# A change to a kernel

A Trainium2 kernel in Tile. Each change is traced through the code before it is run; then its result is given, and at the end why.

## The inputs

From the reference program:

~~~python
D_MODEL = 1024
BATCH = 1
SEQ = 512
DEPTH = 1
F32 = jnp.float32
EPS = 1e-6
MEM_LEN = 256
GRID_W = 64
CONV_W = 3
ML_HEADS = 4
ML_HEAD_DIM = 128
ML_WIDTH = ML_HEADS * ML_HEAD_DIM
ML_CHUNK = 64
NA_HEADS = 8
NA_HEAD_DIM = 64
NA_WIDTH = NA_HEADS * NA_HEAD_DIM
NA_WIN_ROWS_MAX = 8
NA_WIN_COLS = 16
XA_HEADS = 4
XA_HEAD_DIM = 128
XA_WIDTH = XA_HEADS * XA_HEAD_DIM
N_BRANCHES = 3
D_FF = 2816
IN_SPLITS = (ML_WIDTH, ML_WIDTH, ML_WIDTH, ML_WIDTH, 4 * ML_HEADS, 3 * NA_WIDTH, XA_WIDTH, N_BRANCHES * D_MODEL)
IN_WIDTH = sum(IN_SPLITS)
NEG_INIT = -1e30
kernel_name = "hybrid_mlstm_natten_memxattn_block"
_drawn_inputs = setup_inputs
def setup_inputs(seed: int = 0) -> dict:
    key = jax.random.key(seed)
    ks = jax.random.split(key, 24)
    def dense(k, shape, fan_in):
        return jax.random.normal(k, shape, F32) * (fan_in ** -0.5)
    def gain(k, shape):
        return 1.0 + 0.05 * jax.random.normal(k, shape, F32)
    def small(k, shape, scale):
        return scale * jax.random.normal(k, shape, F32)
    L = DEPTH
    return {
        "x": jax.random.normal(ks[0], (BATCH, SEQ, D_MODEL), F32),
        "mem": jax.random.normal(ks[1], (BATCH, MEM_LEN, D_MODEL), F32),
        "mix_norm_g": gain(ks[2], (L, D_MODEL)),
        "w_in": dense(ks[3], (L, D_MODEL, IN_WIDTH), D_MODEL),
        "b_ml_igate": small(ks[4], (L, 2, ML_HEADS), 0.1),
        "b_ml_fgate": jnp.linspace(3.0, 6.0, ML_HEADS, dtype=F32) + small(ks[5], (L, 2, ML_HEADS), 0.1),
        "w_ml_conv": dense(ks[6], (L, CONV_W, 2 * ML_WIDTH), CONV_W),
        "b_ml_conv": small(ks[7], (L, 2 * ML_WIDTH), 0.02),
        "ml_norm_g": gain(ks[8], (L, ML_WIDTH)),
        "na_rpb": small(ks[9], (L, NA_HEADS, 2 * NA_WIN_ROWS_MAX - 1, 2 * NA_WIN_COLS - 1), 0.1),
        "mem_norm_g": gain(ks[10], (L, D_MODEL)),
        "w_mem_kv": dense(ks[11], (L, D_MODEL, 2 * XA_WIDTH), D_MODEL),
        "b_merge_gate": small(ks[12], (L, N_BRANCHES * D_MODEL), 0.02),
        "w_br_ml": dense(ks[13], (L, ML_WIDTH, D_MODEL), ML_WIDTH),
        "w_br_na": dense(ks[14], (L, NA_WIDTH, D_MODEL), NA_WIDTH),
        "w_br_xa": dense(ks[15], (L, XA_WIDTH, D_MODEL), XA_WIDTH),
        "w_out": dense(ks[16], (L, D_MODEL, D_MODEL), D_MODEL),
        "ffn_norm_g": gain(ks[17], (L, D_MODEL)),
        "w_ffn_up": dense(ks[18], (L, D_MODEL, 2 * D_FF), D_MODEL),
        "w_ffn_conv": dense(ks[19], (L, CONV_W, D_FF), CONV_W),
        "b_ffn_conv": small(ks[20], (L, D_FF), 0.02),
        "w_ffn_down": dense(ks[21], (L, D_FF, D_MODEL), D_FF),
        "final_norm_g": gain(ks[22], (D_MODEL,)),
    }
def setup_inputs(seed=0):
    import zlib
    import numpy as np
    out = dict(_drawn_inputs(seed))
    spreads = {}
    factors = {'b_ml_igate': 36.913,
     'b_ml_conv': 8.0,
     'ml_norm_g': 14.486,
     'na_rpb': 26.037,
     'mem_norm_g': 8.0,
     'b_merge_gate': 8.0,
     'b_ffn_conv': 16.286,
     'ffn_norm_g': 4.592}
    for name, (base, spread) in spreads.items():
        noise = np.random.default_rng([zlib.crc32(name.encode()), seed]).standard_normal(out[name].shape)
        drawn = base * np.exp(spread * noise) if base else spread * noise
        out[name] = __import__('jax').numpy.asarray(drawn.astype(out[name].dtype))
    for name, factor in factors.items():
        out[name] = (out[name] * factor).astype(out[name].dtype)
    return out
~~~

## The kernel

This version passes the check below. Parts that the changes do not touch are left out, as marked.

~~~python
import math
from contextlib import ExitStack
import numpy as np
import concourse.bass as bass
import concourse.tile as tile
from concourse import mybir
from concourse.masks import make_identity
from concourse._compat import with_exitstack
F32 = mybir.dt.float32
F32R = mybir.dt.float32r
AF = mybir.ActivationFunctionType
ALU = mybir.AluOpType
AX = mybir.AxisListType
P = 128
S = 512
D = 1024
KT = D // P
NT = S // P
M = 256
DFF = 2816
FT = DFF // P
HF = FT // 2
LF = KT - 2
NU = 15
WARM = 13
RM, RB = 0.75, 1.4
RATE = (0.85, 1.05, 1.2)
EPS = 1e-6
NEG = -1e30
BW = 1088
HWD = 544
UNIT = 2064
ROWS, GW = 8, 64
CW = (0, 8, 24, 32)
C_ML = (128.0 ** -0.5) / 4.0
XSC = 128.0 ** -0.5
GK = math.sqrt(2.0 / math.pi) * 0.044715
GC = 1.0 / 0.044715
VEC = {}
_o = 0
for _n, _w in (("mix_g", 8), ("ffn_g", 8), ("mem_g", 8), ("fin_g", 8), ("mlw", 24), ("mlb", 8),
               ("mgb", 24), ("ffw", 66), ("ffb", 22), ("mlng", 4)):
    VEC[_n] = _o
    _o += _w
NVEC = _o
def block_list():
    L = []
    for i in range(4):
        L.append((("mlq", i), 1024))
    for f in range(4):
        L.append((("mlk", f), 1024))
    for c in range(4):
        n = 272 if c == 0 else 256
        for h in range(2):
            L.append((("tm", c, h), 4 * n))
    for n in ("xaq", "o", "memk", "memv", "naq", "nak"):
        for f in range(4):
            L.append(((n, f), 1024))
    for br in range(3):
        for fp in range(4):
            for f in (2 * fp, 2 * fp + 1) if br < 2 else range(8 if fp == 0 else 0):
                L.append((("g", br, f), 1024))
            L.append((("br", br, fp), 1024))
    for f in range(8):
        L.append((("out", f), 1024))
    for hh in range(2):
        for f in range(HF * hh, HF * (hh + 1)):
            L.append((("ua", f), 1024))
            L.append((("uu", f), 1024))
        for f in range(8 if hh == 0 else LF):
            if hh == 1 and f >= LF - 3:
                i = f - LF + 3
                L.append((("dnl", i), 256 * (4 if i < 2 else 3)))
            for i, n in ((0, 8), (1, 3)):
                L.append((("dn", hh, f, i), n * 128))
    return L
BLOCKS = block_list()
BINDEX = {}
_off = 0
for _i, (_k, _n) in enumerate(BLOCKS):
    BINDEX[_k] = (_i, _off, _n)
    _off += P * _n
WTOTAL = _off
BCOLS = {n: (lambda k: P) for n in ("mlk", "o", "xaq", "memk", "naq", "nak", "g", "out", "ua", "uu", "dn")}
BCOLS.update({n: (lambda k: 512) for n in ("mlq", "memv")})
BCOLS["tm"] = lambda k: 272 if k[1] == 0 else 256
BCOLS["br"] = lambda k: 256
BCOLS["dnl"] = lambda k: 256
@with_exitstack
def hybrid_block(ctx, tc, xT, memT, wflat, vecs, gbias, nabias, outa, outb):
    nc = tc.nc
    V, A, G, PE, SY = nc.vector, nc.scalar, nc.gpsimd, nc.tensor, nc.sync
    cp = ctx.enter_context(tc.tile_pool(name="cp", bufs=1))
    wp = ctx.enter_context(tc.tile_pool(name="wp", bufs=3))
    up = ctx.enter_context(tc.tile_pool(name="up", bufs=NU))
    sp = ctx.enter_context(tc.tile_pool(name="sp", bufs=7))
    tp = ctx.enter_context(tc.tile_pool(name="tp", bufs=2))
    mmp = ctx.enter_context(tc.tile_pool(name="mmp", bufs=4, space=bass.MemoryType.PSUM))
    atp = ctx.enter_context(tc.tile_pool(name="atp", bufs=4, space=bass.MemoryType.PSUM))
    dp = ctx.enter_context(tc.tile_pool(name="dp", bufs=1, space=bass.MemoryType.DRAM))
    uid = [0]
    def nm(s):
        uid[0] += 1
        return f"{s}_{uid[0]}"
    def unit(dt=F32):
        return up.tile([P, UNIT], dt, tag="unit", name=nm("u"))
    def scr(n=512):
        return sp.tile([P, 516], F32, tag="scr", name=nm("s"))[:, :n]
    def tiny(n):
        return tp.tile([P, 32], F32, tag="tiny", name=nm("y"), bufs=12)[:, :n]
    def mmps():
        return mmp.tile([P, 512], F32, tag="mm", name=nm("mm"))
    def atps():
        return atp.tile([P, 512], F32, tag="at", name=nm("at"))
    raws, split = {}, {}
    RAW_AHEAD, SPLIT_AHEAD = 3, 1
    st = {"raw": 0, "split": 0}
    def emit_raw(i):
        key, n = BLOCKS[i]
        _, off, _ = BINDEX[key]
        r = wp.tile([P, BW], F32, tag="raw", name=nm("wr"), bufs=3)
        src = wflat[off:off + P * n].rearrange("(p n) -> p n", p=P)
        raws[i] = r
        if i < 2:
            cuts = (0, P, n // 2, n) if i == 0 else (0, n // 2, n)
            return [(r[:, a:b], src[:, a:b]) for a, b in zip(cuts, cuts[1:])]
        SY.dma_start(r[:, :n], src)
    def halves(i):
        n, c = BLOCKS[i][1], BCOLS[BLOCKS[i][0][0]](BLOCKS[i][0])
        k = n // c
        k0 = k if n <= HWD else (k + 1) // 2
        return c, [(0, k0)] + ([(k0, k)] if k0 < k else [])
    lw = []
    def lastw(k, m):
        if not lw:
            lw.extend(unit(F32R) for _ in range(4))
        q = slice(k % 8 * 256, k % 8 * 256 + m)
        return lw[k // 8][:, q], lw[2 + k // 8][:, q]
    def emit_split(i):
        key, n = BLOCKS[i]
        r = raws.pop(i)
        c, hs = halves(i)
        split[i] = []
        for a, b in hs:
            m = (b - a) * c
            if key[0] == "dnl":
                h, l = lastw(4 * key[1] + a, m)
            else:
                h = wp.tile([P, HWD], F32R, tag="hi", name=nm("wh"), bufs=4)
                l = wp.tile([P, HWD], F32R, tag="lo", name=nm("wl"), bufs=4)
            for u, v in ((0, P), (P, m)) if i == 0 and a == 0 else ((0, m),):
                src = r[:, a * c + u:a * c + v]
                if i == 0 and a == u == 0:
                    V.tensor_copy(h[:, u:v], src)
                else:
                    A.activation(h[:, u:v], src, AF.Copy)
                V.tensor_tensor(l[:, u:v], src, h[:, u:v].bitcast(F32), op=ALU.subtract)
            for k in range(a, b):
                q = slice((k - a) * c, (k - a + 1) * c)
                split[i].append((h[:, q], l[:, q]))
    def weights(key):
        i, _, n = BINDEX[key]
        while st["raw"] <= min(i + RAW_AHEAD, len(BLOCKS) - 1):
            emit_raw(st["raw"])
            st["raw"] += 1
        while st["split"] <= min(i + SPLIT_AHEAD, len(BLOCKS) - 1):
            emit_split(st["split"])
            st["split"] += 1
        return split.pop(i)
    def mm3(ps, lh, ll, rh, rl, start, stop):
        PE.matmul(ps, lh, rh, start=start, stop=False)
        PE.matmul(ps, lh, rl, start=False, stop=False)
        st["mm"] = PE.matmul(ps, ll, rh, start=False, stop=stop).ins
    def split_act(h, l, src, scale=1.0):
        A.activation(h, src, AF.Copy, scale=scale)
        V.scalar_tensor_tensor(l, src, scale, h.bitcast(F32), op0=ALU.mult, op1=ALU.subtract)
    vec = cp.tile([P, NVEC], F32, name="vec")
    gb = cp.tile([P, 16], F32, name="gb")
    def vcol(name, i):
        o = VEC[name] + i
        return vec[:, o:o + 1]
    xk = []
    def load_x(k):
        if k < KT:
            t = scr()
            SY.dma_start(t, xT[:, k, :])
            xk.append(t)
    warm = cp.tile([P, 256], F32R, name="warm")
    V.memset(warm.bitcast(F32), 1.0)
    A.activation(cp.tile([P, 2], F32, name="first"), warm[:, :2].bitcast(F32), AF.Tanh)
    pw = atps()
    for _ in range(WARM):
        PE.matmul(pw[:, :256], warm[:, :P], warm, start=True, stop=True)
    A.dma_start(vec[:, :8], vecs[:, :8])
    w0, w1 = emit_raw(0), emit_raw(1)
    st["raw"] = 2
    load_x(0)
    SY.dma_start(*w0[0])
    SY.dma_start(*w0[1])
    load_x(1)
    SY.dma_start(*w0[2])
    load_x(2)
    SY.dma_start(*w1[0])
    load_x(3)
    SY.dma_start(*w1[1])
    SY.dma_start(vec[:, 8:], vecs[:, 8:])
    SY.dma_start(gb, gbias[0:16].partition_broadcast(P))
    ident = cp.tile([P, P], F32, name="ident")
    make_identity(nc, ident)
    ones = cp.tile([P, P], F32, name="ones")
    G.memset(ones, 1.0)
    onesr = cp.tile([P, P], F32R, name="onesr")
    G.memset(onesr.bitcast(F32), 1.0)
    nhalf = cp.tile([P, 16], F32, name="nhalf")
    G.memset(nhalf, -0.5)
    msk = []
    for d in range(2):
        sgn = 1 if d == 0 else -1
        m = cp.tile([P, P], F32, name=f"msk{d}")
        G.memset(m, 0.0)
        G.affine_select(out=m, in_=m, compare_op=ALU.is_ge, fill=NEG, base=0,
                        pattern=[[sgn, P]], channel_multiplier=-sgn)
        msk.append(m)
    pads = []
    for i in range(2):
        t = cp.tile([P, 514], F32, name=f"pad{i}")
        G.memset(t[:, 0:1], 0.0)
        G.memset(t[:, 513:514], 0.0)
        pads.append(t)
    mgbh = cp.tile([P, 24], F32, name="mgbh")
    V.tensor_scalar(mgbh, vec[:, VEC["mgb"]:VEC["mgb"] + 24], 0.5, None, op0=ALU.mult)
    ngh = cp.tile([P, 4], F32, name="ngh")
    V.tensor_scalar(ngh, vec[:, VEC["mlng"]:VEC["mlng"] + 4], 0.5, None, op0=ALU.mult)
    def rstd_cols(acc, ntok, tag, n=D):
        nt = ntok // P
        ps = atps()
        for t in range(nt):
            PE.matmul(ps[:, t:t + 1], acc[:, t * P:(t + 1) * P], ones[:, 0:1], start=True, stop=True)
        v = tiny(nt)
        V.tensor_scalar(v, ps[:, :nt], 1.0 / n, EPS, op0=ALU.mult, op1=ALU.add)
        col = cp.tile([P, nt], F32, name=f"rc_{tag}")
        G.tensor_tensor(col, v, nhalf[:, :nt], op=ALU.pow)
        return col
    def rstd_row(col, ntok, tag):
        nt = ntok // P
        ch, cl = tp.tile([P, 32], F32R, tag="tiny", name=nm("y"), bufs=12)[:, :nt], tiny(nt)
        A.activation(ch, col, AF.Copy)
        V.tensor_tensor(cl, col, ch.bitcast(F32), op=ALU.subtract)
        pb = atps()
        for n, c in enumerate((ch.bitcast(F32), cl)):
            dg = sp.tile([P, 516], F32R, tag="scr", name=nm("s"))[:, :ntok]
            for t in range(nt):
                V.tensor_scalar(dg[:, t * P:(t + 1) * P], ident, c[:, t:t + 1], None, op0=ALU.mult)
            PE.matmul(pb[:, :ntok], onesr, dg, start=n == 0, stop=n == 1)
        rb = cp.tile([P, ntok], F32, name=f"rb_{tag}", tag=f"rb{ntok}", bufs=2 if ntok == S else 1)
        A.activation(rb, pb[:, :ntok], AF.Copy)
        return rb
    hx = [unit(F32R) for _ in range(4)]
    XH = [hx[k // 4][:, (k % 4) * S:(k % 4 + 1) * S] for k in range(KT)]
    XL = [hx[2 + k // 4][:, (k % 4) * S:(k % 4 + 1) * S] for k in range(KT)]
    acc = cp.tile([P, S], F32, name="acc_x", tag="acc", bufs=1)
    ps_q = [mmps() for _ in range(4)]
    def x_part(k):
        split_act(XH[k], XL[k], xk[k], vcol("mix_g", k))
        if k > 0:
            x_square(k - 1)
        if k == KT - 1:
            x_square(k)
        load_x(k + 4)
    def x_square(k):
        if k == 0:
            A.activation(acc, xk[k], AF.Square)
        else:
            sq = scr()
            A.activation(sq, xk[k], AF.Square)
            G.tensor_tensor(acc, acc, sq, op=ALU.add)
    norm = []
    def proj(key, XHs, XLs, n=S, bank=None, at={}):
        ws = weights(key)
        ps = (bank or mmps)()
        for k in range(KT):
            mm3(ps[:, :n], ws[k][0], ws[k][1], XHs[k], XLs[k], k == 0, k == KT - 1)
            if k in at:
                at[k]()
        return ps
    x_part(0)
    done = 1
    for k in range(KT):
        if k % 2 == 0:
            ws = weights(("mlq", k // 2))
        while done < min(KT, k + 1 + (k > 2)):
            x_part(done)
            done += 1
        wh, wl = ws[k % 2]
        for f in range(4):
            fs = slice(f * P, (f + 1) * P)
            mm3(ps_q[f], wh[:, fs], wl[:, fs], XH[k], XL[k], k == 0, k == KT - 1)
    ps_k = [proj(("mlk", 0), XH, XL, bank=atps, at={1: lambda: norm.append(rstd_cols(acc, S, "x")),
                                                    7: lambda: norm.append(rstd_row(norm[0], S, "x"))})]
    rc, rb = norm
    ps_k.append(proj(("mlk", 1), XH, XL, bank=atps))
    rcc = cp.tile([P, NT], F32, name="rcc")
    V.tensor_scalar(rcc, rc, C_ML, None, op0=ALU.mult)
    npad = [0]
    def conv(ps, rbt, w, b, i, n):
        pad = pads[npad[0] % 2]
        npad[0] += 1
        V.tensor_tensor(pad[:, 1:513], ps, rbt, op=ALU.mult)
        t1 = scr()
        A.activation(t1, pad[:, 0:512], AF.Identity, scale=vcol(w, i), bias=vcol(b, i))
        V.scalar_tensor_tensor(t1, pad[:, 1:513], vcol(w, n + i), t1, op0=ALU.mult, op1=ALU.add)
        V.scalar_tensor_tensor(t1, pad[:, 2:514], vcol(w, 2 * n + i), t1, op0=ALU.mult, op1=ALU.add)
        return t1
    def silu2(dst, sl, c):
        th = scr()
        A.activation(th, c, AF.Tanh, scale=0.5)
        V.scalar_tensor_tensor(c, th, 1.0, c, op0=ALU.add, op1=ALU.mult)
        split_act(dst[0][:, sl], dst[1][:, sl], c)
    qT = [unit(F32R), unit(F32R)]
    kT = [unit(F32R), unit(F32R)]
    for f in range(4):
        silu2(qT, slice(f * S, (f + 1) * S), conv(ps_q[f], rb, "mlw", "mlb", f, 8))
    for f in range(4):
        ps = ps_k[f] if f < 2 else proj(("mlk", f), XH, XL)
        silu2(kT, slice(f * S, (f + 1) * S), conv(ps, rb, "mlw", "mlb", 4 + f, 8))
    mh_u, ml_u = unit(F32R), unit(F32R)
    MH = [mh_u[:, k * M:(k + 1) * M] for k in range(KT)]
    ML = [ml_u[:, k * M:(k + 1) * M] for k in range(KT)]
    macc = cp.tile([P, M], F32, name="acc_m")
    def mem_part(kp):
        t = scr()
        SY.dma_start(t.rearrange("p (k m) -> p k m", k=2), memT[:, 2 * kp:2 * kp + 2, :])
        sq = scr()
        A.activation(sq, t, AF.Square)
        for i in range(2):
            k = 2 * kp + i
            split_act(MH[k], ML[k], t[:, i * M:(i + 1) * M], vcol("mem_g", k))
            if k == 0:
                G.tensor_copy(macc, sq[:, :M])
            else:
                G.tensor_tensor(macc, macc, sq[:, i * M:(i + 1) * M], op=ALU.add)
    Gt = cp.tile([P, NT, 16], F32, name="Gt")
# ... lines 343 to 345 left out
    nav_d = dp.tile([S, 1024], F32R, name="nav_d")
    for c in range(4):
        n = 272 if c == 0 else 256
        pss = [(mmps if c % 2 else atps)() for _ in range(NT)]
        for h in range(2):
            ws = weights(("tm", c, h))
            for t in range(NT):
                tsl = slice(t * P, (t + 1) * P)
                for k in range(4):
                    kk = 4 * h + k
                    ps = pss[t][:, :n]
                    mm3(ps, XH[kk][:, tsl], XL[kk][:, tsl], ws[k][0], ws[k][1], kk == 0, kk == KT - 1)
        for t in range(NT):
            ps = pss[t]
            if c == 0:
                V.scalar_tensor_tensor(Gt[:, t, :], ps[:, :16], rc[:, t:t + 1], gb, op0=ALU.mult, op1=ALU.add)
            if c < 2:
                o = 16 if c == 0 else 0
                A.activation(va[:, t, 2 * c:2 * c + 2, 0:128],
                             ps[:, o:o + 256].rearrange("p (h c) -> p h c", h=2), AF.Copy, scale=rcc[:, t:t + 1])
            else:
                nv = sp.tile([P, 516], F32R, tag="scr", name=nm("nv"))[:, :512]
                nvv = nv.rearrange("p (q y d) -> p q y d", q=2, y=4)
                pv = ps[:, :256].rearrange("p (q e d) -> p q e d", q=2, e=2)
                A.activation(nvv[:, :, 0:4:3, :], pv, AF.Copy, scale=rc[:, t:t + 1])
                for q in range(2):
                    V.scalar_tensor_tensor(nvv[:, q, 1:3, :], pv[:, q], rc[:, t:t + 1], nvv[:, q, 0:4:3, :].bitcast(F32),
                                           op0=ALU.mult, op1=ALU.subtract)
                G.dma_start(nav_d[t * P:(t + 1) * P, (c - 2) * 512:(c - 1) * 512], nv)
    nav_v = nav_d.rearrange("(a r w) f -> a r w f", a=2, r=4)
    def load_vwin(hp):
        vw = unit(F32R)
        for b in range(4):
            for hf in range(2):
                i = 2 * b + hf
                for r in range(4):
                    G.dma_start(vw[r * 32:(r + 1) * 32, i * 256:(i + 1) * 256],
                                nav_v[hf, r, CW[b]:CW[b] + 32, hp * 256:(hp + 1) * 256])
        return vw
    ml = {}
    def ml_prep():
# ... lines 387 to 393 left out
        A.activation(e, af, AF.Exp, scale=-1.0)
        r = tiny(32)
        V.tensor_scalar(r, e, 2.0, None, op0=ALU.add)
        V.reciprocal(r, r)
        z = tiny(32)
        V.tensor_tensor(z, e, r, op=ALU.mult)
        z2 = tiny(32)
        V.tensor_tensor(z2, z, z, op=ALU.mult)
# ... lines 402 to 405 left out
        V.scalar_tensor_tensor(p, p, 1.0, z, op0=ALU.add, op1=ALU.mult)
        mn = tiny(32)
        V.tensor_scalar(mn, f, 0.0, None, op0=ALU.min)
        lf = cp.tile([P, 32], F32, name="lf")
        V.scalar_tensor_tensor(lf, p, -2.0, mn, op0=ALU.mult, op1=ALU.add)
        yield
        lfc = cp.tile([P, NT, 100], F32, name="lfc")
# ... lines 413 to 419 left out
        lr = scr()
        A.activation(lr[:36], pl[:36, :], AF.Copy)
        mr = scr()
        G.memset(mr[:100], 0.0)
        V.tensor_tensor_scan(mr[0:4, :], lr[0:4, :], pl[64:68, :], NEG, op0=ALU.add, op1=ALU.max)
        V.tensor_tensor_scan(mr[32:36, ::-1], lr[32:36, ::-1], pl[96:100, ::-1], NEG, op0=ALU.add, op1=ALU.max)
        on = tp.tile([P, 2 * M], F32, tag="nab", name=nm("on"))
# ... lines 427 to 430 left out
        cu = tp.tile([P, 2 * M], F32, tag="nab", name=nm("cu"))
        G.memset(cu[:36], 0.0)
        V.tensor_tensor_scan(cu[0:4, :], on[0:4, :], lr[0:4, :], 0.0, op0=ALU.mult, op1=ALU.add)
        V.tensor_tensor_scan(cu[32:36, ::-1], on[32:36, ::-1], lr[32:36, ::-1], 0.0, op0=ALU.mult, op1=ALU.add)
        A.activation(mr[64:100], cu[:36], AF.Copy)
        yield
        rr = scr()
        rd = dp.tile([2, 4, S], F32, name="rd")
        yield
        V.tensor_tensor(rr[:36], cu[:36], mr[:36], op=ALU.subtract)
        for d in range(2):
            G.dma_start(rd[d], rr[32 * d:32 * d + 4, :])
# ... lines 443 to 449 left out
        em = cp.tile([P, NT, 36], F32, name="em")
        A.activation(em, pmv[:, :, 0:36], AF.Exp, scale=-1.0)
        tot = cp.tile([P, 4, 2, 4], F32, name="tot")
        V.tensor_copy(tot.rearrange("p t d h -> p (t d h)"), pt[:, :32])
        bi = cp.tile([P, 2, 4, 4, 4], F32, name="bi")
        for d in range(2):
            V.tensor_tensor(bi[:, d, 0], gv[:, :, d, 0, :], pmv[:, :, 64 + 32 * d:68 + 32 * d], op=ALU.subtract)
            for k in range(1, 4):
                if d == 0:
# ... lines 459 to 462 left out
    def ml_all():
        yield from ml_prep()
        rd, em, bi = ml["rd"], ml["em"], ml["bi"]
        def load_R(h):
            R, rm = [], []
            for d in range(2):
                t = tp.tile([P, S], F32, tag="R", name=nm("R"), bufs=4)
                SY.dma_start(t, rd[d, h].partition_broadcast(P))
                R.append(t)
                t = tp.tile([P, S], F32, tag="R", name=nm("R"), bufs=4)
                G.tensor_tensor(t.rearrange("p (j c) -> p j c", j=4), R[d].rearrange("p (j c) -> p j c", j=4),
                                msk[d].unsqueeze(1).to_broadcast([P, 4, P]), op=ALU.add)
                rm.append(t)
            return R, rm
        def kq_part(h, kq, s):
            ps = atps()
            ks, qs = slice(h * S + s * P, h * S + (s + 1) * P), slice(h * S, (h + 1) * S)
            mm3(ps, kT[0][:, ks], kT[1][:, ks], qT[0][:, qs], qT[1][:, qs], True, True)
            A.activation(kq[:, s, :], ps, AF.Copy)
        def slots(J):
            return [(0, s) for s in range(J + 1)] + [(1, s) for s in range(J, NT)]
        def weights_J(h, J, R, rm, kq):
            js = slice(J * P, (J + 1) * P)
            E = tp.tile([P, 5, P], F32, tag="E", name=nm("E"))
            for i, (d, s) in enumerate(slots(J)):
                src = (rm if s == J else R)[d][:, js]
                A.activation(E[:, i, :], src, AF.Exp, bias=bi[:, d, abs(J - s), s, h:h + 1])
            V.tensor_tensor(E[:, 0:J + 1, :], E[:, 0:J + 1, :], kq[:, 0:J + 1, js], op=ALU.mult)
            V.tensor_tensor(E[:, J + 1:5, :], E[:, J + 1:5, :], kq[:, J:4, js], op=ALU.mult)
            return E
        def values_J(h, J, E, H, ss):
            js = slice(J * P, (J + 1) * P)
            ps = atps()
            pv = ps[:, :260].rearrange("p (d c) -> p d c", d=2)
            for d in range(2):
                lst = [(i, s) for i, (dd, s) in enumerate(slots(J)) if dd == d]
                for n, (i, s) in enumerate(lst):
                    PE.matmul(pv[:, d, 0:129], E[:, i, :], va[:, s, h, 0:129], start=n == 0, stop=n == len(lst) - 1)
            den = tiny(2)
            A.activation(den, pv[:, :, 128], AF.Abs)
            emv = em[:, J, :].rearrange("p (a b) -> p a b", b=4)
            V.tensor_tensor(den, den, emv[:, 0:9:8, h], op=ALU.max)
            V.reciprocal(den, den)
            A.activation(H[:, js], pv[:, 0, 0:128], AF.Copy, scale=den[:, 0:1])
            V.scalar_tensor_tensor(H[:, js], pv[:, 1, 0:128], den[:, 1:2], H[:, js], op0=ALU.mult, op1=ALU.add)
            sq = scr(128)
            A.activation(sq, H[:, js], AF.Square, accum_out=ss[:, J:J + 1])
        def normalise(H, ss):
            v = tiny(4)
            V.tensor_scalar(v, ss, 1.0 / 128.0, EPS, op0=ALU.mult, op1=ALU.add)
            rs = tiny(4)
            G.tensor_tensor(rs, v, nhalf[:, :4], op=ALU.pow)
            for J in range(NT):
                js = slice(J * P, (J + 1) * P)
                V.tensor_scalar(H[:, js], H[:, js], rs[:, J:J + 1], None, op0=ALU.mult)
        def emit_y(h, H):
            pt = atps()
            for J in range(NT):
                js = slice(J * P, (J + 1) * P)
                PE.transpose(pt[:, js], H[:, js], ident)
            y = scr()
            V.scalar_tensor_tensor(y, pt, ngh[:, h:h + 1], so[0][:, h * S:(h + 1) * S], op0=ALU.mult, op1=ALU.mult)
            hs = slice(h * S, (h + 1) * S)
            if not yml:
                yml.extend([unit(F32R), unit(F32R)])
            split_act(yml[0][:, hs], yml[1][:, hs], y)
        prev = None
        E = None
        R, rm = load_R(0)
        for h in range(4):
# ... lines 533 to 542 left out
            H = tp.tile([P, S], F32, tag="H", name=nm("H"), bufs=4)
            ss = tiny(4)
            E = weights_J(h, 0, R, rm, kq)
            yield
            for J in range(1, NT):
# ... lines 548 to 551 left out
                E = E2
# ... lines 553 to 561 left out
    def na_all(nq, nk, vw0, yh, yl):
        QZ = [[tp.tile([P, S], F32R, tag="H", name=nm("QZ"), bufs=4) for _ in range(2)] for _ in range(2)]
# ... lines 564 to 566 left out
        def prep(hp):
            qn = nq[:, hp * S:(hp + 1) * S]
            kn = nk[:, hp * S:(hp + 1) * S]
            QL = QZ[hp % 2]
            QS, KS = [], []
            for e in range(2):
                own, oth = slice(64 * e, 64 * e + 64), slice(64 - 64 * e, 128 - 64 * e)
                q2 = tp.tile([P, S], F32R, tag="R", name=nm("QS"), bufs=4)
                k2 = tp.tile([P, S], F32R, tag="R", name=nm("KS"), bufs=4)
                A.activation(q2[own], qn[own], AF.Copy)
                A.activation(k2[own], kn[own], AF.Copy)
                A.activation(q2[oth], qn[own], AF.Copy)
                V.tensor_tensor(k2[oth], kn[own], k2[own].bitcast(F32), op=ALU.subtract)
                V.tensor_tensor(QL[e][own], qn[own], q2[own].bitcast(F32), op=ALU.subtract)
                QS.append(q2)
                KS.append(k2.rearrange("p (r w) -> p r w", r=ROWS))
            return QS, KS, QL
        def bias_tile(i):
            bt = tp.tile([P, 2 * M], F32, tag="nab", name=nm("nab"))
            SY.dma_start(bt, nabias[i // 2, i % 2])
            return bt
        def scores(i, ops, bt):
            QS, KS, QL = ops
# ... lines 590 to 593 left out
            for j in range(2):
                b = 2 * bp + j
                bs = slice(b * P, (b + 1) * P)
                ks = KS[e][:, :, CW[b]:CW[b] + 32]
                PE.matmul(ps[:, j * M:(j + 1) * M], QS[e][:, bs], ks, start=True, stop=False)
                PE.matmul(ps[:, j * M:(j + 1) * M], QL[e][:, bs], ks, start=False, stop=True)
            smv = sm.rearrange("p (a b) -> p a b", a=2)
            for j in range(2):
                js = slice(j * M, (j + 1) * M)
                V.tensor_tensor_reduce(smv[:, j, :], ps[:, js], bt[:, js], 1.0, 2.0 * NEG, ALU.add, ALU.max,
                                       accum_out=mx[:, j:j + 1])
# ... lines 605 to 609 left out
            for j in range(2):
                A.activation(smv[:, j, :], smv[:, j, :], AF.Copy, scale=su[:, j:j + 1])
            return sm
        def transposes(i, sm):
# ... lines 614 to 617 left out
            for bl in range(2):
                w = tp.tile([P, 5, P], F32R, tag="E", name=nm("w")).rearrange("p a b -> p (a b)")
                wv = w[:, :512].rearrange("p (k x q) -> p k x q", k=2, x=2)
                src = pt[:, bl * 256:(bl + 1) * 256].rearrange("p (k q) -> p k q", k=2)
                A.activation(wv[:, :, 0, :], src, AF.Copy)
                V.tensor_tensor(wv[:, :, 1, :], src, wv[:, :, 0, :].bitcast(F32), op=ALU.subtract)
                pp.append(w)
            return pp
        def values(i, pp, vw):
            e, bp = (i // 2) % 2, i % 2
            py = atps()
            for bl in range(2):
                for hf in range(2):
                    c = (2 * (2 * bp + bl) + hf) * 256 + e * P
                    PE.matmul(py[:, bl * 256:(bl + 1) * 256], vw[:, c:c + P], pp[bl][:, hf * 256:(hf + 1) * 256],
                              start=hf == 0, stop=hf == 1)
            return py
        def store(i, py):
            h, bp = i // 2, i % 2
            e = h % 2
            hs, es, os = slice(h // 2 * S, (h // 2 + 1) * S), slice(64 * e, 64 * e + 64), slice(64 - 64 * e, 128 - 64 * e)
            pv = py.rearrange("p (b x q) -> p b x q", b=2, x=2)
            y = scr(256)
            yv = y.rearrange("p (b q) -> p b q", b=2)
            A.activation(yv[es], pv[os, :, 0, :], AF.Copy)
            V.tensor_tensor(yv[es], yv[es], pv[es, :, 1, :], op=ALU.add)
            V.tensor_tensor(yv[es], yv[es], pv[es, :, 0, :], op=ALU.add)
            bs = slice(2 * bp, 2 * bp + 2)
            y4 = y[es].rearrange("p (b r c) -> p b r c", b=2, r=ROWS)
            yhv = yh[es, hs].rearrange("p (r b c) -> p b r c", r=ROWS, b=4)[:, bs]
            ylv = yl[es, hs].rearrange("p (r b c) -> p b r c", r=ROWS, b=4)[:, bs]
            for b in range(2):
                A.activation(yhv[:, b], y4[:, b], AF.Copy)
                V.tensor_tensor(ylv[:, b], y4[:, b], yhv[:, b].bitcast(F32), op=ALU.subtract)
        n = 16
        ops = prep(0)
# ... lines 654 to 673 left out
    def xa_all(xq, mk, mv, yh, yl):
        rt = lambda: tp.tile([P, S], F32R, tag="R", name=nm("X"), bufs=4)
        vv = lambda a: a.rearrange("p (m c) -> p m c", m=2)
        def prep(h):
            q, k = (rt(), rt()), rt()
            split_act(q[0], q[1], xq[:, h * S:(h + 1) * S])
            k = (k[:, :M], k[:, M:])
            split_act(k[0], k[1], mk[:, h * M:(h + 1) * M])
            return q, k
        def prep_v(h):
            v = rt()
            v = (v[:, :M], v[:, M:])
            split_act(vv(v[0]), vv(v[1]), vv(mv)[:, :, h * P:(h + 1) * P])
            return v
        def scores(tq, q, k):
            ps = atps()
            for i in range(2):
                t = 2 * tq + i
                tsl = slice(t * P, (t + 1) * P)
                mm3(ps[:, i * M:(i + 1) * M], q[0][:, tsl], q[1][:, tsl], k[0], k[1], True, True)
            mx = tiny(2)
            psv = ps.rearrange("p (a b) -> p a b", a=2)
# ... lines 696 to 706 left out
        def transposes(tq, sm, pT):
            pt = atps()
            for i in range(2):
                for hf in range(2):
                    PE.transpose(pt[:, (2 * hf + i) * P:(2 * hf + i + 1) * P],
                                 sm[:, i * M + hf * P:i * M + (hf + 1) * P], ident)
            for hf in range(2):
                ms = slice(tq * M, (tq + 1) * M)
                split_act(pT[hf][0][:, ms], pT[hf][1][:, ms], pt[:, hf * M:(hf + 1) * M])
        def values(h, v, pT):
            py = atps()
            for hf in range(2):
                vs = slice(hf * P, (hf + 1) * P)
                mm3(py, v[0][:, vs], v[1][:, vs], pT[hf][0], pT[hf][1], hf == 0, hf == 1)
            hs = slice(h * S, (h + 1) * S)
            split_act(yh[:, hs], yl[:, hs], py)
        q, k = prep(0)
        yield
        prev = None
        for h in range(4):
# ... lines 727 to 731 left out
            pT = [[sp.tile([P, 516], F32R, tag="scr", name=nm("s"))[:, :S] for _ in range(2)] for _ in range(2)]
# ... lines 733 to 741 left out
    quota = [0.0]
    def step(n=1):
        quota[0] += n
        while quota[0] >= 1 and gens:
            try:
                next(gens[0])
                quota[0] -= 1
            except StopIteration:
                gens.pop(0)
        if not gens:
            quota[0] = 0.0
    yml = []
    so = []
    gens.append(ml_all())
    xq = unit()
    for f in range(4):
        ps = proj(("xaq", f), XH, XL)
        V.tensor_tensor(xq[:, f * S:(f + 1) * S], ps, rb, op=ALU.mult)
        mem_part(f)
        step(RB)
    for f in range(4):
        ps = proj(("o", f), XH, XL)
        t = scr()
        V.tensor_tensor(t, ps, rb, op=ALU.mult)
        A.activation(t, t, AF.Tanh, scale=0.5)
        if f == 0:
            so.append(unit())
        if f == 1:
            with tc.issue_after(st["mm"]):
# ... lines 771 to 773 left out
        V.tensor_scalar(so[0][:, f * S:(f + 1) * S], t, 1.0, None, op0=ALU.add)
        step(RB)
    mkv = unit()
    mk, mv = mkv[:, 0:1024], mkv[:, 1024:2048]
    for f in range(4):
        ps = proj(("memk", f), MH, ML, M)
        V.tensor_tensor(mk[:, f * M:(f + 1) * M], ps[:, :M], mrb, op=ALU.mult)
        step(RM)
    pss = [mmps() for _ in range(2)]
    for i in range(4):
        ws = weights(("memv", i))
        for t in range(2):
            tsl = slice(t * P, (t + 1) * P)
            for k in range(2):
                kk = 2 * i + k
                mm3(pss[t], MH[kk][:, tsl], ML[kk][:, tsl], ws[k][0], ws[k][1], kk == 0, kk == KT - 1)
        step(RM)
    for t in range(2):
        A.activation(mv[:, t * 512:(t + 1) * 512], pss[t], AF.Copy, scale=mrc[:, t:t + 1])
    nq, nk = unit(), unit()
    rv = lambda a: a.rearrange("p (r b c) -> p b r c", r=ROWS, b=4)
    for f in range(4):
        ps = proj(("naq", f), XH, XL)
        V.tensor_tensor(nq[:, f * S:(f + 1) * S].rearrange("p (b r c) -> p b r c", r=ROWS, b=4), rv(ps), rv(rb),
                        op=ALU.mult)
        step(RB)
    for f in range(4):
        ps = proj(("nak", f), XH, XL)
        V.scalar_tensor_tensor(nk[:, f * S:(f + 1) * S], ps, 0.125, rb, op0=ALU.mult, op1=ALU.mult)
        step(RB)
    mg = []
    mgv = lambda f: mg[f // 4][:, (f % 4) * S:(f % 4 + 1) * S]
    ys = {0: yml}
    tags = {0: ("ml_all",), 1: ("xa_all",), 2: ("na_all",)}
    def drain(names):
        while any(g.__name__ in names for g in gens):
            step(1)
    for br in range(3):
        gi = (0, 2, 1)[br]
        if br == 0:
            ys[1] = [unit(F32R), unit(F32R)]
            gens.append(xa_all(xq, mk, mv, *ys[1]))
        if br == 1:
            vw0 = load_vwin(0)
            ys[2] = [unit(F32R), unit(F32R)]
            gens.append(na_all(nq, nk, vw0, *ys[2]))
        def gate(f, t):
            ps = proj(("g", br, f), XH, XL, at={3: lambda: step(RATE[br] / 2)})
            V.tensor_tensor(t, ps, rb, op=ALU.mult)
            A.activation(t, t, AF.Tanh, scale=0.5, bias=mgbh[:, gi * 8 + f:gi * 8 + f + 1])
            step(RATE[br] / 2)
            return t
        if br == 2:
            tgu = [unit(), unit()]
            tgs = [gate(f, tgu[f // 4][:, f % 4 * S:(f % 4 + 1) * S]) for f in range(KT)]
        for fp in range(4):
            tg = tgs[2 * fp:2 * fp + 2] if br == 2 else [gate(2 * fp + i, scr()) for i in range(2)]
            drain(tags[br])
            if br == 0 and not mg:
                mg.extend([unit(), unit()])
            yh, yl = ys[br]
            ws = weights(("br", br, fp))
            for i in range(2):
                f = 2 * fp + i
                ps = mmps()
                for k in range(4):
                    ks, fs = slice(k * S, (k + 1) * S), slice(i * P, (i + 1) * P)
                    mm3(ps, ws[k][0][:, fs], ws[k][1][:, fs], yh[:, ks], yl[:, ks], k == 0, k == 3)
                if br == 0:
                    V.scalar_tensor_tensor(mgv(f), tg[i], 1.0, ps, op0=ALU.add, op1=ALU.mult)
                else:
                    V.scalar_tensor_tensor(tg[i], tg[i], 1.0, ps, op0=ALU.add, op1=ALU.mult)
                    V.tensor_tensor(mgv(f), mgv(f), tg[i], op=ALU.add)
            step(RATE[br])
    mhu = [unit(F32R) for _ in range(4)]
    GH = [mhu[k // 4][:, (k % 4) * S:(k % 4 + 1) * S] for k in range(KT)]
    GL = [mhu[2 + k // 4][:, (k % 4) * S:(k % 4 + 1) * S] for k in range(KT)]
    for k in range(KT):
        split_act(GH[k], GL[k], mgv(k), 0.5)
    x2u = [unit(), unit()]
    x2 = [x2u[f // 4][:, (f % 4) * S:(f % 4 + 1) * S] for f in range(KT)]
    h2 = [unit(F32R) for _ in range(4)]
    HH = [h2[k // 4][:, (k % 4) * S:(k % 4 + 1) * S] for k in range(KT)]
    HL = [h2[2 + k // 4][:, (k % 4) * S:(k % 4 + 1) * S] for k in range(KT)]
    acc2 = cp.tile([P, S], F32, name="acc_2", tag="acc", bufs=1)
    for f in range(KT):
        xr = scr()
        SY.dma_start(xr, xT[:, f, :])
        ps = proj(("out", f), GH, GL)
        V.tensor_tensor(x2[f], ps, xr, op=ALU.add)
# ... lines 864 to 870 left out
    acc3 = cp.tile([P, S], F32, name="acc_3", tag="acc", bufs=1)
    x2v = [u[:, :4 * S].rearrange("p (f s) -> p f s", f=4) for u in x2u]
    gfin = cp.tile([P, 256], F32, name="gfin")
# ... lines 874 to 876 left out
    def power(v):
        col = tiny(v.shape[-1])
        G.tensor_tensor(col, v, nhalf[:, :v.shape[-1]], op=ALU.pow)
        return col
    def last_tiles(U, UL_):
        ws = [w for i in range(3) for w in weights(("dnl", i))]
        w5 = weights(("dn", 1, LF - 1, 0)) + weights(("dn", 1, LF - 1, 1))
        def half_tile(f, cs, at={}):
            ps = mmps()[:, :Hf]
            fs = slice((f - LF) * P, (f - LF + 1) * P) if f >= LF else slice(0, P)
            for k in range(HF):
                w = ws[k] if f >= LF else w5[k]
                mm3(ps, w[0][:, fs], w[1][:, fs], U[k][:, cs], UL_[k][:, cs], k == 0, k == HF - 1)
                if k in at:
                    at[k]()
            xf = x2[f][:, cs]
            V.tensor_tensor(xf, ps, xf, op=ALU.add)
            sq = scr(Hf)
            A.activation(sq, xf, AF.Square)
            V.tensor_tensor(acc3[:, cs], acc3[:, cs], sq, op=ALU.add)
            A.activation(xf, xf, AF.Copy, scale=vcol("fin_g", f))
        for f in range(LF - 1, KT):
            half_tile(f, slice(0, Hf))
        def cols_a():
            ps = atps()
            for t in range(2):
                PE.matmul(ps[:, t:t + 1], acc3[:, t * P:(t + 1) * P], ones[:, 0:1], start=True, stop=True)
            v = tiny(2)
            V.tensor_scalar(v, ps[:, :2], 1.0 / D, EPS, op0=ALU.mult, op1=ALU.add)
            col = power(v)
            half["d"] = scr(Hf)
            for t in range(2):
                V.tensor_scalar(half["d"][:, t * P:(t + 1) * P], ident, col[:, t:t + 1], None, op0=ALU.mult)
        def row_a():
            pb = atps()
            PE.matmul(pb[:, :Hf], ones, half["d"], start=True, stop=True)
            half["r"] = scr(Hf)
            A.activation(half["r"], pb[:, :Hf], AF.Copy)
        def scale_a(eng, *tiles):
            for i in tiles:
                eng.tensor_tensor(x2[i][:, :Hf], x2[i][:, :Hf], half["r"], op=ALU.mult)
        def store_a(i):
            SY.dma_start(outa[i * P:(i + 4) * P, :].rearrange("(f p) s -> p f s", p=P), x2v[i // 4][:, :, :Hf])
        half_tile(LF - 1, slice(Hf, S), {5: cols_a, HF - 1: row_a})
        for i in (0, 4):
            scale_a(V, *range(i, i + 4))
            store_a(i)
        for t in range(2, NT):
            tsl, osl = slice(t * P, (t + 1) * P), slice((t - 2) * P, (t - 1) * P)
            last = t == NT - 1
            ps = mmps()[:, :256]
            pts = [atps(), mmps()]
            r = scr(256)
            def turn(i):
                PE.transpose(pts[i // 4][:, i % 4 * P:(i % 4 + 1) * P], x2[i][:, tsl], ident)
            def sums():
                pc = atps()
                PE.matmul(pc[:, :1], acc3[:, tsl], ones[:, 0:1], start=True, stop=True)
                v0 = tiny(1)
                V.tensor_scalar(v0, pc[:, :1], 1.0 / D, EPS, op0=ALU.mult, op1=ALU.add)
                return v0
            for k in range(HF):
                mm3(ps, U[k][:, tsl], UL_[k][:, tsl], ws[k][0], ws[k][1], k == 0, k == HF - 1)
                if k == 1:
                    for i in range(LF, KT):
                        turn(i)
                    A.activation(r, pts[1][:, 256:], AF.Copy)
                if k == 3:
                    v0 = sums()
# ... lines 946 to 954 left out
            if last:
                A.activation(ob[:, :256], pts[1][:, :256], AF.Copy)
                V.tensor_tensor_reduce(sq, r, r, 1.0 / D, v0, ALU.mult, ALU.add, accum_out=v)
                col = power(v)
                A.activation(oa[:, :256], pts[0][:, :256], AF.Copy, scale=col)
                SY.dma_start(outb[osl, :256], oa[:, :256])
                V.scalar_tensor_tensor(ob[:, 256:], r, col, gfin, op0=ALU.mult, op1=ALU.mult)
                V.tensor_scalar(ob[:, :256], ob[:, :256], col, None, op0=ALU.mult)
                SY.dma_start(outb[osl, 512:], ob)
                A.activation(oa[:, 256:], pts[0][:, 256:], AF.Copy, scale=col)
                A.dma_start(outb[osl, 256:512], oa[:, 256:])
                continue
# ... lines 967 to 969 left out
            col = power(v)
            A.activation(oa, pts[0], AF.Copy, scale=col)
            SY.dma_start(outb[osl, :512], oa)
            A.activation(ob[:, :256], pts[1][:, :256], AF.Copy, scale=col)
            V.scalar_tensor_tensor(ob[:, 256:], r, col, gfin, op0=ALU.mult, op1=ALU.mult)
            SY.dma_start(outb[osl, 512:], ob)
    for hh in range(2):
        gu = [unit(F32R) for _ in range(6)]
        UH = [gu[k // 4][:, (k % 4) * S:(k % 4 + 1) * S] for k in range(HF)]
        UL = [gu[3 + k // 4][:, (k % 4) * S:(k % 4 + 1) * S] for k in range(HF)]
        for j in range(HF):
            f = HF * hh + j
            if f == 0:
                wa, wu = weights(("ua", f)), weights(("uu", f))
                pa, pu = mmps(), mmps()
                for k in range(KT):
                    if k < KT - 1:
                        mm3(pa, wa[k][0], wa[k][1], HH[k], HL[k], k == 0, False)
                for k in range(KT - 1):
                    mm3(pu, wu[k][0], wu[k][1], HH[k], HL[k], k == 0, False)
                k = KT - 1
                mm3(pa, wa[k][0], wa[k][1], HH[k], HL[k], False, True)
                rc2 = rstd_cols(acc2, S, "2")
                mm3(pu, wu[k][0], wu[k][1], HH[k], HL[k], False, True)
            else:
                pa = pa1 if f == 1 else proj(("ua", f), HH, HL)
            if f == 0:
                pa1 = proj(("ua", 1), HH, HL)
                rb2 = rstd_row(rc2, S, "2")
            c = conv(pa, rb2, "ffw", "ffb", f, FT)
# ... lines 1000 to 1005 left out
            if f > 0:
                pu = proj(("uu", f), HH, HL)
            V.tensor_tensor(c, pu, c, op=ALU.mult)
            split_act(UH[j], UL[j], c, 0.5)
        for f in range(KT if hh == 0 else LF - 1):
            ws = weights(("dn", hh, f, 0)) + weights(("dn", hh, f, 1))
            ps = mmps()
            for k in range(HF):
                mm3(ps, ws[k][0], ws[k][1], UH[k], UL[k], k == 0, k == HF - 1)
            V.tensor_tensor(x2[f], ps, x2[f], op=ALU.add)
            if hh == 1:
                if f == 0:
                    A.activation(acc3, x2[f], AF.Square)
                else:
                    sq = scr()
                    A.activation(sq, x2[f], AF.Square)
                    G.tensor_tensor(acc3, acc3, sq, op=ALU.add)
                A.activation(x2[f], x2[f], AF.Copy, scale=vcol("fin_g", f))
        if hh == 1:
            last_tiles(UH, UL)
def _tiles(a):
    return a.reshape(-1, P, a.shape[1]).transpose(1, 0, 2)
def _layout(inp):
    w_in = inp["w_in"][0]
# ... lines 1030 to 1040 left out
    wd = _tiles(inp["w_ffn_down"][0])
    parts = []
    for key, n in BLOCKS:
        kind = key[0]
        if kind == "mlq":
            b = wi[:, 2 * key[1]:2 * key[1] + 2, c_q:c_q + 512]
        elif kind in ("mlk", "o", "xaq", "naq", "nak"):
            c = {"mlk": c_k, "o": c_o, "xaq": c_xq, "naq": c_nq, "nak": c_nk}[kind] + key[1] * P
            b = wi[:, :, c:c + P]
        elif kind == "tm":
            _, c, h = key
            ks = slice(4 * h, 4 * h + 4)
            if c == 0:
                b = np.concatenate([wi[:, ks, c_g:c_g + 16], wi[:, ks, c_v:c_v + 256]], axis=2)
# ... lines 1055 to 1106 left out
def kernel(**inputs):
# ... lines 1108 to 1112 left out
    args = {k: nc.dram_tensor(k, v.shape, mybir.dt.from_np(v.dtype), kind="ExternalInput").ap() for k, v in arrays.items()}
    oa = nc.dram_tensor("outa", (D, S // 2), F32, kind="ExternalOutput").ap()
    ob = nc.dram_tensor("outb", (S // 2, D), F32, kind="ExternalOutput").ap()
# ... lines 1116 to 1121 left out
~~~

## The check

Each version is built for the chip and then run in the instruction-level simulator with its race detector on. The run must end, and the outputs must be finite and agree with the reference within bounds. A version can fail by a data race, a semaphore race, a deadlock, NaN or inf, wrong values, a read of memory that it has not written, or a refusal by the build. The simulator fills memory that was never written with NaN and refuses most reads of bytes that still belong to an earlier tile. Tile gives a tile its slot at its first write; tiles of one tag take their slots in the order in which the code first writes them, while other ready work may be reordered; a deadlock over slots is found when the kernel is built.

## Change 1, to the kernel above

~~~diff
--- before.py
+++ after.py
@@ -29,7 +29,8 @@
 NEG = -1e30
 BW = 1088
 HWD = 544
-UNIT = 2064
+WT = 1088
+UNIT = 2112
 ROWS, GW = 8, 64
 CW = (0, 8, 24, 32)
 C_ML = (128.0 ** -0.5) / 4.0
@@ -74,6 +75,8 @@
             for i, n in ((0, 8), (1, 3)):
                 L.append((("dn", hh, f, i), n * 128))
     return L
+FORMS = tuple((1, 8 * i) for i in range(8)) + tuple((2, 8 * i) for i in range(8)) + tuple((4, 16 * i) for i in range(4)) \
+    + ((-1, 0), (-1, 32))
 BLOCKS = block_list()
 BINDEX = {}
 _off = 0
@@ -130,6 +133,24 @@
         k = n // c
         k0 = k if n <= HWD else (k + 1) // 2
         return c, [(0, k0)] + ([(k0, k)] if k0 < k else [])
+    def layout(key):
+        if key[0] in ("ua", "uu"):
+            return FORMS[(2 * key[1] + (key[0] == "uu")) % len(FORMS)]
+        return 1, 0
+    def form(w, step, at, m, c):
+        if step == 2:
+            e = w[:, at:at + 2 * m].rearrange("p (j x) -> p x j", x=2)
+            h, l = e[:, 0, :], e[:, 1, :]
+        elif step == 4:
+            e = w[:, at:at + 2 * m].rearrange("p (y j z x) -> p x y z j", y=2, x=2, z=2)
+            h, l = e[:, 0], e[:, 1]
+            return h, l, [(h[:, k // 2, k % 2], l[:, k // 2, k % 2]) for k in range(4)]
+        else:
+            h, l = w[:, at:at + m], w[:, WT - m:] if m > 512 else w[:, 512 + at:512 + at + m]
+        q = [slice(k * c, (k + 1) * c) for k in range(m // c)]
+        if step == -1:
+            h, l = h[:, ::-1], l[:, ::-1]
+        return h, l, [(h[:, s], l[:, s]) for s in q]
     lw = []
     def lastw(k, m):
         if not lw:
@@ -145,19 +166,23 @@
             m = (b - a) * c
             if key[0] == "dnl":
                 h, l = lastw(4 * key[1] + a, m)
+                parts = [(h[:, k * c:(k + 1) * c], l[:, k * c:(k + 1) * c]) for k in range(b - a)]
             else:
-                h = wp.tile([P, HWD], F32R, tag="hi", name=nm("wh"), bufs=4)
-                l = wp.tile([P, HWD], F32R, tag="lo", name=nm("wl"), bufs=4)
+                step, at = layout(key)
+                w = wp.tile([P, WT], F32R, tag="w", name=nm("w"), bufs=4)
+                h, l, parts = form(w, step, at, m, c)
             for u, v in ((0, P), (P, m)) if i == 0 and a == 0 else ((0, m),):
                 src = r[:, a * c + u:a * c + v]
+                if len(h.shape) == 4:
+                    A.activation(h, src.rearrange("p (y z j) -> p y z j", y=2, z=2), AF.Copy)
+                    V.tensor_tensor(l, src.rearrange("p (y z j) -> p y z j", y=2, z=2), h.bitcast(F32), op=ALU.subtract)
+                    continue
                 if i == 0 and a == u == 0:
                     V.tensor_copy(h[:, u:v], src)
                 else:
                     A.activation(h[:, u:v], src, AF.Copy)
                 V.tensor_tensor(l[:, u:v], src, h[:, u:v].bitcast(F32), op=ALU.subtract)
-            for k in range(a, b):
-                q = slice((k - a) * c, (k - a + 1) * c)
-                split[i].append((h[:, q], l[:, q]))
+            split[i].extend(parts)
     def weights(key):
         i, _, n = BINDEX[key]
         while st["raw"] <= min(i + RAW_AHEAD, len(BLOCKS) - 1):
~~~

### Trace

1. The diff in order.
   - `WT = 1088` is new. `UNIT` goes from 2064 to 2112, so each of the 15 slots of tag "unit" grows by 48 words.
   - `FORMS` is new, with 8 + 8 + 4 + 2 = 22 pairs of (step, offset).
   - `layout(key)` is new: ua and uu blocks index FORMS, and every other block gets (1, 0).
   - `form(w, step, at, m, c)` is new: it builds views h and l in one tile, plus one pair per k-tile.
   - `emit_split`, dnl branch: `parts` is built from the `lastw` slices.
   - `emit_split`, other branch: tags "hi" and "lo" (4 slots of 544 words each) become tag "w" (4 slots of 1088 words).
   - `emit_split`, copy loop: a four-dimensional path is added.
   - `emit_split`, end: the slicing loop becomes `split[i].extend(parts)`.
   - No PSUM tile, semaphore or DMA is touched.

2. Sizes reaching `form`. `halves` is unchanged.
   - 1024 words with c=128: k=8, k0=4, two halves of m=512.
   - mlq and memv, c=512: k=2, k0=1, m=512. br and the later tm blocks, c=256: m=512.
   - tm with c=0: 1088 words, c=272, k=4, k0=2, m=544.
   - dn with 3 tiles: n=384 ≤ 544, one part of m=384.
   - dnl does not enter `form`.

3. Step 1 with offset 0. The line is `h, l = w[:, at:at + m], w[:, WT - m:] if m > 512 else w[:, 512 + at:512 + at + m]`. Does the conditional swallow the tuple? It binds only the second element, so h is always the first slice. For m=544, h is [0,544) and l is [544,1088). For m=512 they are [0,512) and [512,1024). For m=384 they are [0,384) and [512,896). All are disjoint and inside 1088.

4. Step 1 with an offset, for ua/uu only, m=512. The first, `("ua", 0)`, takes (1,0); `("uu", 0)` takes (1,8); `("uu", 3)` takes (1,56). There h is [56,568) and l is [568,1080). This stays inside the tile.

5. Step 2, first at `("ua", 4)`. `w[:, at:at + 2 * m]` is 1024 words, and the largest offset 56 ends at 1080. `"p (j x) -> p x j"` with x=2 puts h on even words and l on odd words, 512 each. Part k is `h[:, 128k:128k+128]`, words at + 256k + 2j. The writer uses `h[:, u:v]` with u=0, v=512 through the same view, so element j of part k is source column 128k+j. That is the old mapping.

6. Step 4, indices 16 to 19, so f=8, 9, 19 and 20. `"p (y j z x) -> p x y z j"` on 1024 words gives j=128. Strides are y 512, j 4, z 2, x 1. `h = e[:, 0]` has shape [P,2,2,128], and l is offset by one word. The largest offset 48 ends at 1072.
   Is the k order kept? The source is `"p (y z j) -> p y z j"`, where block 2y+z is source k-tile k. The parts are `h[:, k // 2, k % 2]`, giving y=k//2 and z=k%2. For k=2, the source columns 256..383 go to y=1, z=0, words at + 512 + 4j, and the part reads those words. The order agrees. The words 512y+4j+2z+x are all distinct, so h and l never overlap.

7. Are three free dimensions legal on these engines? ACT writes one and DVE reads and writes them. The Trainium skill's page on DVE scalar operands describes the tensor-tensor form as three 3-D patterns, and partitions are counted apart from the step pairs. The kernel already runs a DVE multiply on `"p (b r c) -> p b r c"` with a permuted PSUM input, and an ACT copy to `nvv[:, :, 0:4:3, :]`. The new operands have no more dimensions and sit in SBUF at steps and starts that are multiples of 4 bytes. The partition remains dim 0.

8. Step −1, indices 20 and 21, so `("ua", 10)`, `("uu", 10)` and the pair at f=21. The code makes q from forward slices, then reverses: `h, l = h[:, ::-1], l[:, ::-1]`. Are the parts reversed against the write? Both the writer's `h[:, 0:512]` and the part `h[:, s]` are taken from the already reversed view. Column 0 sits at word at+511 for both. The source is forward, so column numbering is preserved. For at=32, l spans [544,1056). Reversed views already occur as DVE operands in `lr[32:36, ::-1]`.

9. Can TensorE take steps 2, 4 and −1 as the stationary operand? ua/uu parts enter `PE.matmul(ps, lh, rh)` as lhsT, [128,128] with one element step. The skill's SBUF page says later dims are element steps along the partition, copied as written within a 16-bit field. The TensorE page's step range for fast weight load includes negatives, though that mode itself excludes fp32. No printed rule forbids these steps. Other kinds, including those used as the moving operand (tm, memv, dnl), keep step 1.

10. Dtypes. `w` is F32R, h and l inherit it, and `h.bitcast(F32)` keeps the element width. ACT rounds into h, then DVE writes source minus h into l, as before. Numerics stay the same.

11. Block 0. mlq 0 at a=0 uses (0,128) and (128,512) on 2-D h, the first copied by DVE. `len(h.shape) == 4` is false there, so the old path runs. For the 4-D form the loop has the single range (0, m), so `continue` skips nothing.

12. dnl. `lastw(4 * key[1] + a, m)` is unchanged. For the 768-word block, a=0,b=2 gives two parts and a=2,b=3 gives one of 256. The old loop produced the same pairs. Its columns end at 2048, inside 2112.

13. Ordering and slots. Each half formerly took one hi and one lo slot of four; now it takes one w slot of four. The run-ahead is the same, released by the same matmuls. RAW from ACT to DVE on h, and from both to PE, is tracked on the tile. Interleaved words could at most add dependencies between accesses that are already in sequence. No new wait cycle follows.

14. Unwritten words. Gaps such as [0,at) in w are never read. Every part lies within views fully written by the instructions of its half.

15. Names. `step` inside `emit_split` is a local and does not disturb the later function `step`. `layout` does not collide with `_layout`.

16. UNIT. Printed uses slice at most 2048 words, apart from va. The creation of `va` is left out (lines 343 to 345); its printed uses index 0:128 and 0:129 explicitly. Whether the unseen view depends on 2064 = 16·129 cannot be settled; a derived width 132 would serve those indices.

17. Space. Tag w costs 4·4352 = 17408 bytes, exactly the old hi plus lo. Units grow by 15·192 = 2880 bytes per partition. Tiles in left-out lines (kq among them) prevent a total, so only the growth is known, and it is small.

18. Weighing. No certain fault was found. The riskiest new access is the step-4 weight view, closed by `(h[:, k // 2, k % 2], l[:, k // 2, k % 2])` matching the `(y z j)` source. What remains is a refusal by the build, over space, the hidden va view, or a strided or reversed F32R stationary operand. A pass is forecast.

Verdict before the run: it passes the check (chance of passing: 77 in 100).

### Result

The version was refused by the build.

~~~text
AssertionError: matmul: the stationary operand (lhsT) lowers to [[1088, 128], [-1, 128]], whose free dimension has a negative step; the compiler back end reads the stationary operand back to front, so lhsT cannot be reversed (the compiler back end: "RHS AP cannot have negative stride")
  line 1142, in kernel: hybrid_block(tc, outa=oa, outb=ob, **args)
  line 1020, in hybrid_block: pa = pa1 if f == 1 else proj(("ua", f), HH, HL)
  line 307, in proj: mm3(ps[:, :n], ws[k][0], ws[k][1], XHs[k], XLs[k], k == 0, k == KT - 1)
  line 196, in mm3: PE.matmul(ps, lh, rh, start=start, stop=False)
~~~

## Trying a fix

The message refuses a stationary operand whose free dimension is [-1, 128]; [1088, 128] is the row step of the WT-wide tile over 128 partitions. `FORMS` gives (-1, 0) at index 20, so `weights(("ua", 10))` gets parts sliced after `h, l = h[:, ::-1], l[:, ::-1]`, and `mm3` passes `ws[k][0]` as lhsT. Write and read agree on columns, but lhsT may not step backwards. Steps 1, 2 and 4 came first and were accepted. The same slip waits at `("uu", 10)`, and at both blocks of f=21, since 42 and 43 modulo 22 are 20 and 21. Those two entries need a positive step. Reversing only the write would misorder the weight columns. Forward forms keep 22 entries and every other block's layout; the reversal branch is then dead and goes.

~~~diff
--- before.py
+++ after.py
@@ -77,5 +77,5 @@
     return L
 FORMS = tuple((1, 8 * i) for i in range(8)) + tuple((2, 8 * i) for i in range(8)) + tuple((4, 16 * i) for i in range(4)) \
-    + ((-1, 0), (-1, 32))
+    + ((1, 0), (1, 32))
 BLOCKS = block_list()
 BINDEX = {}
@@ -149,6 +149,4 @@
             h, l = w[:, at:at + m], w[:, WT - m:] if m > 512 else w[:, 512 + at:512 + at + m]
         q = [slice(k * c, (k + 1) * c) for k in range(m // c)]
-        if step == -1:
-            h, l = h[:, ::-1], l[:, ::-1]
         return h, l, [(h[:, s], l[:, s]) for s in q]
     lw = []
~~~

All lhsT views now step by 1, 2 or 4. The two changed forms put h at [0,512) or [32,544) and l at [512,1024) or [544,1056), disjoint and inside 1088. Tag w keeps four slots and its size. What the refusal may have hidden is the space for 2880 more bytes of units, a slot deadlock, or a race over the interleaved h and l. No printed line shows any of these, so a pass is likely. Chance of passing: 85 in 100.

The patched version passed the check.

The pass confirms that the two forward entries close the refusal and that space, slots and the forms of steps 2 and 4 hold; the patched version was not run on a chip. It cures the fault and adds no order. It gives up the reversed layouts: `(1, 0)` and `(1, 32)` repeat entries already in `FORMS`. Dropping the two entries would be another mend, at the cost of shifting later blocks' forms. Removing the dead branch was not tested alone.

## Why change 1 failed

The deciding rule comes from the build's message: the free dimension of a stationary operand may not have a negative step, whether or not the write and the read agree on the columns. Before change 1, the weight parts that reached `PE.matmul` as lhsT were forward slices, `h[:, q]` and `l[:, q]`, so none of them broke the rule.

On a chip. The build refuses this version, so no program exists and nothing reaches a chip.

The trace in hindsight. Step 9 went wrong. It asked the right question and closed it with "No printed rule forbids these steps", which is only the absence of a rule. Its support was weak: the step range it cites is a condition of fast weight load, a mode that step 9 itself said excludes fp32. It gives no general permission for a negative step.

Step 8 cited `lr[32:36, ::-1]`, a DVE operand, which says nothing of lhsT. Its column bookkeeping is right. The novelty could be seen in the code: no `PE.matmul` in the printed lines before the change took a reversed stationary operand. The builder's rule itself was not printed.

Step 18 named a reversed stationary operand among the remaining risks but still forecast a pass. It called the step-4 weight view the riskiest new access, which was the wrong choice: the patched version keeps all four step-4 forms and all eight step-2 forms as stationary operands. The other risks it named, space and the `va` view, remain in the patched version, with `UNIT = 2112` and tag "w" kept, and it passed. The recounted numbers of steps 2 to 6, 12 and 17 hold.

To carry over. When a change reverses a view that reaches `PE.matmul`, find which operand it becomes: the build refuses a negative free-dimension step on lhsT, even where the write and the read agree on every column.
